# A change to a kernel

A Trainium2 kernel in Tile. Each change is traced through the code before it is run; then its result is given, and at the end why.

## The inputs

From the reference program:

~~~python
D_MODEL = 1024
BATCH = 1
SEQ = 1024
DEPTH = 1
CHUNK = 64
A_HEADS = 8
A_DK = 128
A_DV = 128
A_CONV = 4
A_W = A_HEADS * A_DV
B_HEADS = 16
B_DH = 64
B_W = B_HEADS * B_DH
B_PREV_CHUNKS = 8
B_MAX_REL = 256
B_REL_SIZE = CHUNK - 1 + B_MAX_REL + 1
D_FF = 2816
FFN_CONV = 3
N_BRANCHES = 2
IN_SPLITS = (3 * A_W, 4 * A_W, 4 * A_W + A_HEADS, 4 * A_W + 2 * A_HEADS,
             4 * A_W + 2 * A_HEADS + B_W, 4 * A_W + 2 * A_HEADS + 2 * B_W,
             4 * A_W + 2 * A_HEADS + 3 * B_W)
IN_COLS = 4 * A_W + 2 * A_HEADS + 3 * B_W + N_BRANCHES * D_MODEL
DEEPNORM_ALPHA = (2.0 * DEPTH) ** 0.25
DEEPNORM_BETA = (8.0 * DEPTH) ** -0.25
LN_EPS = 1e-5
RMS_EPS = 1e-6
L2_EPS = 1e-6
NEG_INF = -1e30
kernel_name = "hybrid_deltanet_bandattn_convffn_deepnorm_adaln"
_drawn_inputs = setup_inputs
def setup_inputs(seed: int = 0) -> dict:
    key = jax.random.key(seed)
    ks = jax.random.split(key, 24)
    def nrm(k, shape, scale):
        return jax.random.normal(k, shape, jnp.float32) * scale
    L = DEPTH
    x = nrm(ks[0], (BATCH, SEQ, D_MODEL), 1.0)
    c = nrm(ks[1], (BATCH, D_MODEL), 1.0)
    w_ada = nrm(ks[2], (L, D_MODEL, 6 * D_MODEL), D_MODEL ** -0.5)
    b_ada = nrm(ks[3], (L, 6 * D_MODEL), 0.02)
    w_in = nrm(ks[4], (L, D_MODEL, IN_COLS), D_MODEL ** -0.5)
    b_gate = nrm(ks[5], (L, N_BRANCHES * D_MODEL), 0.1)
    conv_a = nrm(ks[6], (L, A_CONV, 3 * A_W), A_CONV ** -0.5)
    a_log = jnp.log(jax.random.uniform(ks[7], (L, A_HEADS), jnp.float32, minval=1.0, maxval=16.0))
    dt = jnp.exp(jax.random.uniform(ks[8], (L, A_HEADS), jnp.float32,
                                    minval=math.log(1e-3), maxval=math.log(1e-1)))
    dt_bias = dt + jnp.log(-jnp.expm1(-dt))
    norm_a = 1.0 + nrm(ks[9], (L, A_DV), 0.05)
    rel_bias = nrm(ks[10], (L, B_HEADS, B_REL_SIZE), 0.2)
    w_branch_a = nrm(ks[11], (L, A_W, D_MODEL), A_W ** -0.5)
    w_branch_b = nrm(ks[12], (L, B_W, D_MODEL), B_W ** -0.5)
    w_o = nrm(ks[13], (L, D_MODEL, D_MODEL), DEEPNORM_BETA * D_MODEL ** -0.5)
    ln1_g = 1.0 + nrm(ks[14], (L, D_MODEL), 0.05)
    ln1_b = nrm(ks[15], (L, D_MODEL), 0.02)
    w_up = nrm(ks[16], (L, D_MODEL, 2 * D_FF), D_MODEL ** -0.5)
    conv_ffn = nrm(ks[17], (L, FFN_CONV, 2 * D_FF), FFN_CONV ** -0.5)
    b_conv_ffn = nrm(ks[18], (L, 2 * D_FF), 0.02)
    w_down = nrm(ks[19], (L, D_FF, D_MODEL), DEEPNORM_BETA * D_FF ** -0.5)
    ln2_g = 1.0 + nrm(ks[20], (L, D_MODEL), 0.05)
    ln2_b = nrm(ks[21], (L, D_MODEL), 0.02)
    return {"x": x, "c": c, "w_ada": w_ada, "b_ada": b_ada, "w_in": w_in, "b_gate": b_gate,
            "conv_a": conv_a, "a_log": a_log, "dt_bias": dt_bias, "norm_a": norm_a,
            "rel_bias": rel_bias, "w_branch_a": w_branch_a, "w_branch_b": w_branch_b, "w_o": w_o,
            "ln1_g": ln1_g, "ln1_b": ln1_b, "w_up": w_up, "conv_ffn": conv_ffn,
            "b_conv_ffn": b_conv_ffn, "w_down": w_down, "ln2_g": ln2_g, "ln2_b": ln2_b}
def setup_inputs(seed=0):
    import zlib
    import numpy as np
    out = dict(_drawn_inputs(seed))
    spreads = {}
    factors = {'b_ada': 3.365,
     'b_gate': 8.0,
     'norm_a': 6.548,
     'rel_bias': 8.0,
     'ln1_b': 2.762,
     'b_conv_ffn': 8.0,
     'ln2_b': 2.756}
    for name, (base, spread) in spreads.items():
        noise = np.random.default_rng([zlib.crc32(name.encode()), seed]).standard_normal(out[name].shape)
        drawn = base * np.exp(spread * noise) if base else spread * noise
        out[name] = __import__('jax').numpy.asarray(drawn.astype(out[name].dtype))
    for name, factor in factors.items():
        out[name] = (out[name] * factor).astype(out[name].dtype)
    return out
~~~

## The kernel

This version passes the check below. Parts that the changes do not touch are left out, as marked.

~~~python
import math
from contextlib import ExitStack, contextmanager, nullcontext
import concourse.bass as bass
import concourse.tile as tile
from concourse import mybir
from concourse.masks import make_identity
from concourse._compat import with_exitstack
F32 = mybir.dt.float32
F32R = mybir.dt.float32r
AF = mybir.ActivationFunctionType
ALU = mybir.AluOpType
AX = mybir.AxisListType
PSUM = bass.MemoryType.PSUM
DRAM = bass.MemoryType.DRAM
P = 128
S = 1024
D = 1024
NK = 8
NT = 8
HA = 8
HB = 16
ALPHA = 2.0 ** 0.25
LN_EPS = 1e-5
RMS_EPS = 1e-6
L2_EPS = 1e-6
NEG = -1e30
PF = 0
PC = 2000
NB = {}
RB = 3
WB = 3
H0 = 1
LAG0 = 2
PTR = 0
G0 = 3
HM = 3
GA = (3, 2, 2, 2, 2, 2, 1)
INV0, INV00, INVS, OUT0, OUTS, TAIL0 = 38,180,14,14,8,10
WA, WB0 = 9, 10
EP = (4,12)
OL = (1,3,5)
EPP = 1
POM = 1
PO = ((1, 5, 2, 3, 7, 6, 4), (1, 5, 2, 3, 7, 6, 4))
ED = ((4,0),(5,0),(5,1),(6,0))
MS = 6
LP = (2,14)
TS = (0,1,2)
PL = (0,1,2,3)
XM = (0,2,4,6,7)
XP = (0,2)
_T, _E0, _E1 = ([f"{n}{i}" for i in range(m)] for n, m in (("T", 4), ("A", 7), ("B", 7)))
def _at(group, step_, n, first=0):
    return tuple((group, first + step_ * i) for i in range(n))
OB = (*_T, *_E0[0::2], *_E1[0:4], *_at("GO", 1024, 4))
MA = (_E1[5], _E1[6], _E0[1], _E0[3], _E0[5], "GT", "SA", "SB")
AT = {
# ... lines 58 to 63 left out
    "one": _at("C", 0, 1, 736),
    "tmp": tuple(_T), "dT": _at("G", 0, 1), "fa": _at("G", 0, 1, 1024), "dd": _at("G", 0, 1, 2048),
    "xt": _at("G", 0, 1, 3072), "zd": _at("G", 0, 1, 3584),
    "ft": _at("F", 256, 2), "pr": _at("F", 256, 2, 512), "gt": _at("GG", 512, 2),
    "vn": _at("V", 128, 3), "sn": _at("V", 128, 3, 384), "jk": _at("V", 0, 1, 768),
    **{n: (_E0[i], _E1[i]) for i, n in enumerate(("y0", "y1", "am", "at", "kd", "vs", "sz"))},
    "smss": _at("SM", 16, 2), "smtail": _at("SM", 4, 2, 32),
    **{"sm" + n: _at("SM", 8, 2, 40 + 16 * i)
# ... lines 72 to 74 left out
    "phx": _at("X", 512, 2), "plx": _at("X", 512, 2, 256),
    "bt": _at("GA", 640, 2), "sb": (*_at("GA", 640, 4, 1280), ("FA", 384)),
    "ot": (("GA", 3840), ("FA", 0)), "mx": _at("FA", 4, 8, 256),
    "gb": _at("GB", 512, 2), "macc": _at("M", 0, 1),
    "st": _at("ST", 12, 2), "mv": _at("ST", 4, 4, 36), "gtb": (_E1[0],),
    "r": (_E1[3], ("GL", 0)), "x1": _at("GL", 1024, 2, 1024),
# ... lines 81 to 94 left out
RINGS = {"d": (0, 1, 2), "c": (3, 4), "m": (5, 6), "i": (7,), "px": (3,), "pm": (4,),
# ... lines 96 to 99 left out
class Pool:
    def __init__(self, pool, bufs):
        self.pool, self.bufs, self.count = pool, bufs, {}
    def tile(self, shape, dtype, *, tag, name, bufs=None):
        n = bufs or self.bufs
        i = self.count.get(tag, 0)
        self.count[tag] = i + 1
        return self.pool.tile(shape, dtype, tag=f"{tag}_{i % n}", name=name, bufs=1)
@contextmanager
def open_pool(tc, name, bufs=1, **kw):
    with tc.tile_pool(name=name, bufs=1, reuse_waits="tile", **kw) as p:
        yield Pool(p, bufs)
# ... lines 112 to 118 left out
):
    nc = tc.nc
    PE, DVE, ACT, POOL, SP = nc.tensor, nc.vector, nc.scalar, nc.gpsimd, nc.sync
    dbg = dbg or {}
    def pool(name, **kw):
        return open_pool(tc, name, **kw)
    def dump(key, src):
        if key in dbg:
            SP.dma_start(dbg[key], src)
    def f(ap):
        return ap.bitcast(F32)
    class Chain:
        def __init__(self, engine, ins):
            self.engine, self.ins = engine, ins
        def __getattr__(self, op):
            def call(*args, **kw):
                with tc.issue_after(self.ins) if self.ins else nullcontext():
                    r = getattr(self.engine, op)(*args, **kw)
                self.ins = r.ins
                return r
            return call
    def split(h, l, src, he, le):
        if he is ACT or isinstance(he, Chain):
            he.copy(h, src)
        else:
            he.tensor_copy(h, src)
        return le.tensor_tensor(l, src, f(h), ALU.subtract).ins
    def load_split(h, l, src, he, le, a=1):
        raw = W.tile([P, 1024], F32, tag="raw", bufs=RB, name=nm("raw"))
        SP.dma_start(raw.rearrange("p (a b) -> p a b", a=a) if a > 1 else raw, src)
        split(h, l, raw, he, le)
    def kview(w, c0, n):
        return w[:, c0:c0 + n].rearrange("(k p) n -> p k n", p=P)
# ... lines 152 to 157 left out
    oa_d = scr.tile([NK, P, S], F32, tag="oa_d", name="oa_d")
    ob_d = scr.tile([NK, P, S], F32, tag="ob_d", name="ob_d")
    x1_d = scr.tile([NT, P, D], F32, tag="x1_d", name="x1_d")
    rel_d = scr.tile([HB, P, 768], F32, tag="rel_d", name="rel_d")
    mod_d = scr.tile([1, 4 * D], F32, tag="mod_d", name="mod_d")
    gcum_d = scr.tile([HA, S], F32, tag="gcum_d", name="gcum_d")
    qk_d = scr.tile([2 * NK, P, S], F32, tag="qk_d", name="qk_d")
    gates_d = scr.tile([2 * NK, P, S], F32, tag="gates_d", name="gates_d")
    ident = cst.tile([P, P], F32, tag="ident", name="ident")
    make_identity(nc, ident)
    mhalf = cst.tile([P, 2 * NT], F32, tag="mhalf", name="mhalf")
    POOL.memset(mhalf, -0.5)
    ones = cst.tile([P, P], F32, tag="ones", name="ones")
    DVE.memset(ones, 1.0)
    VO = {"c": 0, "b_ada": 8, "b_gate": 56, "b_ffn": 72, "conv_a": 116, "norm": 212,
          "ln1g": 213, "ln1b": 221, "conv_f": 229}
    vt = cst.tile([P, 361], F32, tag="vt", name="vt")
    def col(key, i):
        return vt[:, VO[key] + i:VO[key] + i + 1]
    uid = [0]
    def nm(s):
        uid[0] += 1
        return f"{s}_{uid[0]}"
    W = ctx.enter_context(pool("W"))
    hpool = ctx.enter_context(pool("hT"))
    hh = hpool.tile([P, NK, S], F32R, tag="hh", name="hh")
    hl = hpool.tile([P, NK, S], F32R, tag="hl", name="hl")
    slots = ctx.enter_context(pool("slots"))
    banks = ctx.enter_context(tc.tile_pool(name="ps", bufs=1, reuse_waits="tile", space=PSUM))
    turn, groups = {}, {}
    def group(key, slot, n, dtype=F32):
        if slot in ("hh", "hl"):
            groups[key] = hpool.tile([P, n], dtype, tag=slot, name=nm(slot))
        else:
            groups[key] = place(slot, [P, n], dtype, slot)
    def place(at, shape, dtype, name):
        if isinstance(at, str):
            if at[0] == "W":
                i = int(at[1:])
                return W.pool.tile(shape, dtype, tag=f"{('raw', 'wh', 'wl')[i // 3]}_{i % 3}", name=nm(name), bufs=1)
            return slots.tile(shape, dtype, tag=at, name=nm(name))
        v = groups[at[0]][:, at[1]:at[1] + math.prod(shape[1:])]
        if len(shape) == 3:
            v = v.rearrange("p (a b) -> p a b", a=shape[1])
        elif len(shape) == 4:
            v = v.rearrange("p (a b c) -> p a b c", a=shape[1], b=shape[2])
        return v
    def step(ring, seq):
        i = turn.get(ring, 0)
        turn[ring] = i + 1
        return seq[i % len(seq)]
    def ring(key, shape, dtype=F32):
        return place(step(key, AT[key]), shape, dtype, key)
    def pbank(name, ring_):
        b = step("ps_" + ring_, RINGS[ring_])
        return banks.tile([P, 512], F32, tag=f"b{b}", name=name, bufs=1)
    def mtile(name, tag="m"):
        return pbank(name, tag)
    def dhalf(name):
        return pbank(name, "d")
    def wblock(src, a, he=ACT, le=POOL):
        wh = W.tile([P, 1024], F32R, tag="wh", bufs=WB, name=nm("wh"))
        wl = W.tile([P, 1024], F32R, tag="wl", bufs=WB, name=nm("wl"))
        load_split(wh, wl, src, he, le, a)
        return (wh.rearrange("p (a b) -> p a b", a=a), wl.rearrange("p (a b) -> p a b", a=a))
    def mm_fm(ps, w, rh, rl, n, ks=range(NK)):
        wh, wl = w
        for k in ks:
            for a, r in ((wh, rh), (wh, rl), (wl, rh)):
                i = PE.matmul(ps, a[:, k, :], r[k][:, 512 * n:512 * n + 512],
                              start=(k == 0 and a is wh and r is rh),
                              stop=(k == NK - 1 and a is wl))
        return i
# ... lines 231 to 245 left out
    csil = cst.tile([P, NK], F32, tag="csil", name="csil")
    hbg = ring("hbg", [P, 2 * NK])
    def vectors(o, group, eng=SP):
        v = ring("v0", [P, P])
        r = 0
        for s_ in group:
            n = s_.shape[0]
            eng.dma_start(v[r:r + n, :], s_)
            r += n
        pv = pbank(nm("pv"), "px")
        PE.transpose(pv[:, :r], v[:r, :], ident[:r, :r])
        ACT.copy(vt[:, o:o + r], pv[:, :r])
    def rows(v):
        return v.rearrange("(r p) -> r p", p=P)
# ... lines 260 to 262 left out
    GC = 7 * D + 2 * HA
    one = ring("one", [P, 1])
# ... lines 265 to 276 left out
    def ab_weights():
        raw = ring("rab", [P, NK, 16])
        SP.dma_start(raw, kview(w_in2, 4 * D, 16))
        wab = ring("wab", [P, NK, 32], F32R)
        split(wab[:, :, 0:16], wab[:, :, 16:32], raw, DVE, DVE)
        al = ring("al", [P, HA])
        dtb = ring("dtb", [P, HA])
        SP.dma_start(al, a_log.partition_broadcast(P).rearrange("p o h -> p (o h)"))
        SP.dma_start(dtb, dt_bias.partition_broadcast(P).rearrange("p o h -> p (o h)"))
        ACT.activation(al, al, AF.Exp)
        return wab, al, dtb
    def ada_cols(j, n):
        kk = NK // 2 // n
# ... lines 290 to 295 left out
        acc = ring(f"acc{n - 1}", [P, 2, n * P])
# ... lines 297 to 305 left out
    def load_x(j):
        xj = ring("xj", [P, NT, P])
        mark0["x"] = SP.dma_start(xj, x2[:, j * P:j * P + P].rearrange("(t p) n -> p t n", p=P)).ins
        return xj
    LEAD, LAG = 2, LAG0
    first = {"k": (D, "d", "d"), "g": (GC, "m", "m"), "q": (0, "d", "i")}
    wfirst, pend = {}, {}
    def first_weights(m):
        wfirst[m] = wblock(kview(w_in2, first[m][0], P), NK, ACT, DVE)
    def dense_chunk(k):
        for m in first:
            if m not in pend:
                pend[m] = [pbank(nm("pfirst"), r) for r in first[m][1:]]
            for n in range(2):
                mark0["mm"] = mm_fm(pend[m][n], wfirst[m], hhk, hlk, n, [k]).ins
# ... lines 321 to 324 left out
    for j in range(NK):
# ... lines 326 to 332 left out
        for n in range(2):
            N = slice(512 * n, 512 * n + 512)
# ... lines 335 to 361 left out
    for n in range(2):
        N = slice(512 * n, 512 * n + 512)
        ps = pbank(nm("pabt"), ("pm", "px")[n])[0:32, :]
# ... lines 365 to 373 left out
    def t8(name):
        t_ = work[:, 64 * len(used):64 * len(used) + 64]
        used.append(name)
        return t_.rearrange("p (h t) -> p h t", h=HA)
# ... lines 378 to 386 left out
    ACT.activation(e, e, AF.Exp, scale=-1.0)
# ... lines 388 to 408 left out
    gt = work[0:64, 0:P]
# ... lines 410 to 417 left out
    dt_, dd = ring("dT", [P, NT, P]), ring("dd", [P, NT, P])
    xt, zd = ring("xt", [P, NT, 64]), ring("zd", [P, NT, 64])
    for z_ in (dt_, dd, xt, zd):
        POOL.memset(z_, 0.0)
    B = [slice(32 * i, 32 * i + 32) for i in range(4)]
    def big(name):
        return ring(name if name in ("y0", "y1", "am", "at", "kd", "vs", "sz") else "tmp", [P, NT, P])
    def flat(t_):
        return t_.rearrange("p t d -> p (t d)")
    def mbank(name, tag="m"):
        return mtile(nm(name), tag).rearrange("p (t d) -> p t d", t=4)
    def sm(name, n=NT):
        return ring("sm" + name, [P, n])
    def rsq(v, key, n=NT):
        r_ = sm("r" + key, n)
        POOL.tensor_tensor(r_, v, mhalf[:, 0:n], ALU.pow)
        return r_
    class Lane:
        def __init__(self):
            self.pinned = False
        def __getattr__(self, op):
            def call(*args, **kw):
                r = getattr(PE, op)(*args, **kw)
                return tc.keep_in_program_order(r) if self.pinned else r
            return call
    lane = Lane()
    def project(ps, w, n):
        for k in range(NK):
            for a, r in ((w[0], hhk), (w[0], hlk), (w[1], hhk)):
                lane.matmul(ps, a[:, k, :], r[k][:, 512 * n:512 * n + 512],
                            start=(k == 0 and a is w[0] and r is hhk),
                            stop=(k == NK - 1 and a is w[1]))
                yield 1
    def halves(name, col0, use, ready=None):
        w = None if ready else wblock(kview(w_in2, col0, P), NK)
        for n in range(2):
            ps = ready[n] if ready else dhalf(nm(name))
            if not ready:
                yield from project(ps, w, n)
            use(n, slice(512 * n, 512 * n + 512), ps)
    class Conv:
        def __init__(self, h, m):
            self.ti = m * NK + h
            self.ready = pend.pop("qkv"[m], None) if h == 0 else None
            self.w = None if self.ready else wblock(kview(w_in2, self.ti * P, P), NK)
            self.y = big(f"y{m}")
            self.tail = sm("tail", 3)
# ... lines 465 to 484 left out
    def sumsq(dst, src, junk=None):
        if junk is None:
            junk = ring("jk", [P, P])
        ACT.activation(junk, src, AF.Square, accum_out=dst)
    def decay(h, c):
        gb = c["gb"] = big("gb")
        SP.dma_start(flat(gb),
                     gcum_d[h:h + 1, :].partition_broadcast(P).rearrange("p o s -> p (o s)"))
        mm = c["mm"] = big("mm")
        DVE.tensor_tensor(mm, gb, gc[:, h, :].unsqueeze(2).to_broadcast([P, NT, P]),
                          ALU.subtract)
        ACT.activation(flat(mm), flat(mm), AF.Abs)
        ACT.activation(flat(mm), flat(mm), AF.Exp, scale=-1.0)
        ACT.activation(flat(gb), flat(gb), AF.Exp)
        egl = c["egl"] = sm("egl")
        DVE.tensor_copy(egl, gb[:, :, P - 1])
    def keys(h, c, g):
        kT, kd, ss = c["kT"], c["kd"], c["ss"]
        pk = mbank("pk")
        for t in range(4):
            lane.transpose(pk[:, t, :], kT[:, 4 * g + t, :], ident)
        for t in range(4):
            u = 4 * g + t
            sumsq(ss[:, u:u + 1], pk[:, t, :])
        for t in range(4):
            u = 4 * g + t
            DVE.tensor_scalar(kd[:, u, :], pk[:, t, :], c["mm"][:, u, P - 1:P], None, ALU.mult)
    def rates(h, c):
        kss = sm("kss")
        DVE.tensor_scalar(kss, c["ss"][:, 0:NT], L2_EPS, None, ALU.add)
        rk = rsq(kss, "k")
        bk = c["bk"] = sm("bk")
        DVE.tensor_tensor(bk, rk, beta[:, h, :], ALU.mult)
        bkk = c["bkk"] = sm("bkk")
        DVE.tensor_tensor(bkk, bk, rk, ALU.mult)
        nbe = c["nbe"] = sm("nbe")
        DVE.scalar_tensor_tensor(nbe, bkk, -1.0, eg[:, h, :], ALU.mult, ALU.mult)
    def gram(h, c, g):
        kT, am = c["kT"], c["am"]
        pk = mbank("pkk")
        for t in range(4):
            lane.matmul(pk[:, t, :], kT[:, 4 * g + t, :], kT[:, 4 * g + t, :],
                        start=True, stop=True)
        for t in range(4):
            u = 4 * g + t
            DVE.scalar_tensor_tensor(am[:, u, :], pk[:, t, :], c["bkk"][:, u:u + 1],
                                     c["mm"][:, u, :], ALU.mult, ALU.mult)
    def blocks_out(h, c):
        am, mm = c["am"], c["mm"]
        fa_d = scr.tile([4, NT, 32, 32], F32, tag="fa_d", bufs=2, name=nm("fa_d"))
# ... lines 535 to 544 left out
    def scores(h, c, g):
        G = slice(4 * g, 4 * g + 4)
        pk = mbank("pkq")
        for t in range(4):
            lane.matmul(pk[:, t, :], c["kT"][:, 4 * g + t, :], c["qT"][:, 4 * g + t, :],
                        start=True, stop=True)
        DVE.tensor_tensor(c["at"][:, G, :], pk, c["mm"][:, G, :], ALU.mult)
    def queries(h, c, g):
        pk = mbank("pq")
        for t in range(4):
            lane.transpose(pk[:, t, :], c["qT"][:, 4 * g + t, :], ident)
        for t in range(4):
            u = NT + 4 * g + t
            sumsq(c["ss"][:, u:u + 1], pk[:, t, :], pk[:, t, :])
    def values(h, c, g):
        pv = mbank("pv")
        for t in range(4):
            lane.transpose(pv[:, t, :], c["vT"][:, 4 * g + t, :], ident)
        for t in range(4):
            u = 4 * g + t
            ACT.activation(c["vs"][:, u, :], pv[:, t, :], AF.Copy, scale=c["bk"][:, u:u + 1])
    def feed(h, n_gates, mods):
        c = cs[h]
# ... lines 568 to 581 left out
        c["vT"] = v.y
        mod = mod_rows(mods[0]) if mods else iter(())
        next(mod, None)
        yield from v.half(0)
        c["am"] = big("am")
        for g in range(2):
            gram(h, c, g)
            yield 4
        blocks_out(h, c)
        if h == 0:
            for key in ("kT", "qT"):
                dump(key, flat(c[key]))
        yield from v.half(1)
        if h == 0:
            dump("vT", flat(c["vT"]))
        c["at"] = big("at")
        for g in range(2):
            scores(h, c, g)
            yield 4
        c["sz"], szw = big("sz"), wblock(kview(w_in2, 3 * D + h * P, P), NK)
        if mods[1:]:
            run(mod)
            mod = mod_rows(mods[1])
            next(mod)
        for n in range(2):
            ps = dhalf(nm("pz"))
            yield from project(ps, szw, n)
            ACT.activation(flat(c["sz"])[:, 512 * n:512 * n + 512], ps, AF.Silu)
            if n == 0:
                for g in range(2):
                    queries(h, c, g)
                    yield 2
                eq = c["eq"] = sm("eq")
                DVE.tensor_scalar(eq, c["ss"][:, NT:], P * RMS_EPS, P * RMS_EPS * L2_EPS, ALU.mult, ALU.add)
                POOL.tensor_tensor(flat(c["qT"]), flat(c["qT"]), flat(c["gb"]), ALU.mult)
        c["vs"] = big("vs")
        for g in range(2):
            values(h, c, g)
            yield 2
        run(mod)
        for i in range(n_gates + 1):
            if i == (h == 1):
                with tc.high_priority(offset=PF):
                    stage_solve(h, c)
            if i < n_gates:
                yield from gate_block(next(gates))
    def stage_solve(h, c):
        fa = c["fa"]
        ft = ring("ft", [P, 8, 32])
        POOL.tensor_copy(ft, tt0)
        for i in range(1, 32):
            pr = ring("pr", [P, 8, 32])
            DVE.tensor_tensor(pr[:, :, 0:i + 1], ft[:, :, 0:i + 1],
                              fa[:, i:i + 1, 0:i + 1].to_broadcast([P, 8, i + 1]), ALU.mult)
            DVE.tensor_reduce(ft[:, :, i:i + 1], pr[:, :, 0:i + 1], AX.X, ALU.add, negate=True)
        fr = ring("pr", [P, 8, 32])
        DVE.transpose(fr.rearrange("p c j -> p (c j)"), ft.rearrange("p c j -> p (c j)"))
        for b in (1, 3, 0, 2):
            for q in range(4):
                dst = dd[B[b], :, 32 * b + 8 * q:32 * b + 8 * q + 8]
                s_ = fr[B[q], :, 8 * b:8 * b + 8].rearrange("p c t -> p t c")
                if q % 2:
                    ACT.copy(dst, s_)
                else:
                    DVE.tensor_copy(dst, s_)
        for b in (1, 3, 0, 2):
            DVE.transpose(dt_[B[b], :, B[b]], dd[B[b], :, B[b]])
    def stage_inverse(h, c):
        am = c["am"]
        B0, B1, B2, B3 = B
        lo_, hi_ = slice(0, 64), slice(64, P)
        def ibank(name, n):
            return mtile(nm(name), "i")[:, 0:NT * n].rearrange("p (t d) -> p t d", t=NT)
        px_ = ibank("pxt", 64)
        for u in range(NT):
            for i, j, o in ((B0, B1, slice(0, 32)), (B2, B3, slice(32, 64))):
                lane.matmul(px_[i, u, o], am[:, u, i], dt_[:, u, j], start=True, stop=True)
        ACT.activation(xt[B0, :, 0:32], px_[B0, :, 0:32], AF.Copy, scale=-1.0)
        ACT.activation(xt[B2, :, 32:64], px_[B2, :, 32:64], AF.Copy, scale=-1.0)
        for b in (B2, B3):
            POOL.tensor_copy(am[b, :, b], dt_[b, :, b])
        POOL.memset(am[B1, :, B0], 0.0)
        POOL.memset(am[B3, :, B2], 0.0)
        for b in (B0, B1):
            POOL.tensor_copy(am[b, :, b], dt_[b, :, b])
        yield
        py = ibank("py", 32)
        for u in range(NT):
            lane.matmul(py[B2, u, :], dd[:, u, B2], xt[:, u, 32:64], start=True, stop=True)
            lane.matmul(py[B0, u, :], dd[:, u, B0], xt[:, u, 0:32], start=True, stop=True)
            lane.matmul(py[B1, u, :], xt[:, u, 0:32], dd[:, u, B0], start=True, stop=True)
        DVE.tensor_copy(am[B2, :, B3], py[B2])
        DVE.tensor_copy(dd[B1, :, B0], py[B1])
        ACT.copy(am[B0, :, B1], py[B0])
        yield
        pz = ibank("pzz", 64)
        for u in range(NT):
            lane.matmul(pz[lo_, u], am[:, u, lo_], am[:, u, hi_], start=True, stop=True)
        ACT.activation(zd[lo_], pz[lo_], AF.Copy, scale=-1.0)
        POOL.memset(am[hi_, :, lo_], 0.0)
        yield
        pT = ibank("pT", 64)
        for u in range(NT):
            lane.matmul(pT[lo_, u], dd[:, u, lo_], zd[:, u], start=True, stop=True)
        DVE.tensor_copy(am[lo_, :, hi_], pT[lo_])
        yield
    def stage_chain(h, c):
        kT, qT, kd, vs, am, at = (c[k] for k in ("kT", "qT", "kd", "vs", "am", "at"))
        st_ = None
        so = c["so"] = sm("so")
        for t in range(NT):
            if t:
                pks = mtile(nm("pks"), "c")
                lane.matmul(pks[:, 0:P], kT[:, t, :], st_, start=True, stop=True)
                DVE.scalar_tensor_tensor(vs[:, t, :], pks[:, 0:P], c["nbe"][:, t:t + 1],
                                         vs[:, t, :], ALU.mult, ALU.add)
                yield
            pv = mtile(nm("pvn"), "c")
            lane.matmul(pv[:, 0:P], am[:, t, :], vs[:, t, :], start=True, stop=True)
            vn = ring("vn", [P, P])
            ACT.copy(vn, pv[:, 0:P])
            yield
            if t < NT - 1:
                pu = mtile(nm("pu"), "c")
                lane.matmul(pu[:, 0:P], kd[:, t, :], vn, start=True, stop=True)
                sn = ring("sn", [P, P])
                if t == 0:
                    DVE.tensor_copy(sn, pu[:, 0:P])
                else:
                    DVE.scalar_tensor_tensor(sn, st_, c["egl"][:, t:t + 1], pu[:, 0:P],
                                             ALU.mult, ALU.add)
            po = mtile(nm("po"), "c")
            lane.matmul(po[:, 0:P], at[:, t, :], vn, start=True, stop=(t == 0))
            if t:
                lane.matmul(po[:, 0:P], qT[:, t, :], st_, start=False, stop=True)
            ACT.copy(at[:, t, :], po[:, 0:P])
            sumsq(so[:, t:t + 1], po[:, 0:P], po[:, 0:P])
            st_ = sn
            yield
    def stage_out(h, c):
        at, sz, so = c["at"], c["sz"], c["so"]
# ... lines 723 to 727 left out
        for g in range(2):
            pt_ = mbank("pt", "c")
            for t in range(4):
                lane.transpose(pt_[:, t, :], at[:, 4 * g + t, :], ident)
            szg = flat(sz)[:, 512 * g:512 * g + 512]
            DVE.scalar_tensor_tensor(szg, flat(pt_), col("norm", 0), szg,
# ... lines 734 to 740 left out
        if h == 0:
            dump("oa0", flat(sz))
    Q0 = 4 * D + 2 * HA
    def qk_block(i):
        def use(n, N, ps):
            gt_ = ring("gt", [P, 512])
            ACT.copy(gt_, ps)
            SP.dma_start(qk_d[i][:, N], gt_)
        return halves("pqk", Q0 + i * P, use)
    def late_qk_block(i):
        w = wblock(kview(w_in2, Q0 + i * P, P), NK)
        raw = W.tile([P, S], F32, tag="raw", bufs=RB, name=nm("raw"))
        for n in range(2):
            ps = pbank(nm("pqk"), "qkv")
            mm_fm(ps, w, hhk, hlk, n)
            N = slice(512 * n, 512 * n + 512)
            ACT.copy(raw[:, N], ps)
            SP.dma_start(qk_d[i][:, N], raw[:, N])
    def gate_block(j):
        if isinstance(j, tuple):
            return qk_block(j[0])
        def use(n, N, ps):
            gt_ = ring("gt", [P, 512])
            ACT.activation(gt_, ps, AF.Tanh, bias=hbg[:, j:j + 1], scale=0.5)
            SP.dma_start(gates_d[j][:, N], gt_)
        return halves("pgt", GC + j * P, use, pend.pop("g", None))
    def mod_rows(cb):
        C = slice(2 * D + 512 * cb, 2 * D + 512 * cb + 512)
        acc = ring("gt", [P, 512])
        for k0 in range(0, NK, 2):
            rv = W.tile([P, 2, 512], F32, tag="raw", bufs=RB, name=nm("raw"))
            SP.dma_start(rv, w_ada2[k0 * P:(k0 + 2) * P, C].rearrange("(k p) n -> p k n", p=P))
            for k in (k0, k0 + 1):
                if k == 0:
                    DVE.tensor_scalar(acc, rv[:, 0, :], csil[:, 0:1], None, ALU.mult)
                else:
                    DVE.scalar_tensor_tensor(acc, rv[:, k - k0, :], csil[:, k:k + 1], acc,
                                             ALU.mult, ALU.add)
        yield
        pr_ = mtile(nm("pmod"), "i")
        lane.matmul(pr_, ones, acc, start=True, stop=True)
        row = ring("gt", [P, 512])[0:1, :]
        SP.dma_start(row, b_ada[:, C])
        DVE.tensor_tensor(row, row, pr_[0:1, :], ALU.add)
        SP.dma_start(mod_d[:, 512 * cb:512 * cb + 512], row)
    cs = [{} for _ in range(HA)]
    gates = iter([*range(1, 2 * NK), *((i,) for i in EP)])
    def run(stream):
        for _ in stream:
            pass
    def wave(stream, offset):
        with tc.high_priority(offset=offset):
            return next(stream, "end") != "end"
    run(gate_block(0))
    run(feed(0, G0, ()))
    lane.pinned = True
    older = None
    for h in range(HA - 1):
        fill, done = feed(h + 1, GA[h], (h, HA - 1)[:1 + (h == HM)]), 0
        total = 4 * 48 + 48 * GA[h] + 32 + 4
        if older is None:
            waves = []
        else:
            waves = [(older, OUT0), (older, OUT0 + OUTS), (older, OUT0 + 2 * OUTS)]
        inv, chain = stage_inverse(h, cs[h]), stage_chain(h, cs[h])
        i0 = INV0 if h else INV00
        waves += [(inv, i0 + INVS * i) for i in range(4)]
        c0 = i0 + 4 * INVS
        gaps = [WB0 if i % 3 == 0 else WA for i in range(22)]
        pos = [sum(gaps[:i]) for i in range(23)]
        waves += [(chain, c0 + (total - TAIL0 - c0) * p / pos[-1]) for p in pos]
        for stream, at_ in waves:
            while done < at_:
                done += next(fill, total)
            wave(stream, PC)
        while wave(chain, PC):
            pass
        if older is not None:
            while wave(older, PC):
                pass
        run(fill)
        older = stage_out(h, cs[h])
    lane.pinned = False
    for stream in (older, stage_inverse(HA - 1, cs[-1]), stage_chain(HA - 1, cs[-1]), stage_out(HA - 1, cs[-1])):
        while wave(stream, PC):
            pass
    def qk_proj(c0, p):
        if (c0 - Q0) // P + p in EP + LP:
            raw = W.tile([P, S], F32, tag="raw", bufs=RB, name=nm("raw"))
            SP.dma_start(raw, qk_d[(c0 - Q0) // P + p])
            for n in range(2):
                yield slice(512 * n, 512 * n + 512), raw[:, 512 * n:512 * n + 512]
            return
        w = wblock(kview(w_in2, c0 + p * P, P), NK)
        halves = []
        for n in range(2):
            ps = pbank(nm("pqk"), "qkv")
            for k in range(NK):
                for a, r in ((w[0], hh), (w[0], hl), (w[1], hh)):
                    PE.matmul(ps, a[:, k, :], r[:, k, 512 * n:512 * n + 512],
                              start=(k == 0 and a is w[0] and r is hh),
                              stop=(k == NK - 1 and a is w[1]))
            yield slice(512 * n, 512 * n + 512), ps
    def v_proj(g):
        w = [wblock(w_in2[4 * P * i:4 * P * i + 4 * P,
# ... lines 846 to 848 left out
        for t in range(NT):
            ps = pbank(nm("pv"), "qkv")
            for k in range(NK):
                wh, wl = w[k // 4]
                for r, a in ((hh, wh), (hh, wl), (hl, wh)):
                    PE.matmul(ps[:, 0:256], r[:, k, t * P:t * P + P], a[:, k % 4, :],
                              start=(k == 0 and r is hh and a is wh),
                              stop=(k == NK - 1 and r is hl))
            for q in range(2):
                dst = vts[q][t // 4][:, t % 4]
                src = ps[:, P * q:P * q + P].rearrange("p (e d) -> p e d", e=2)
                ACT.copy(dst[:, :, 0:64], src)
                DVE.tensor_tensor(dst[:, :, 64:P], src, f(dst[:, :, 0:64]), ALU.subtract)
        return vts
    def attention(h, qs_, khh, kll, vt_, ob):
# ... lines 864 to 870 left out
        for ts in ((0, 1), (2, 3), (4,), (5,), (6,), (7,)) if z else ((0, 1), (2, 3), (4, 5), (6, 7)):
            t0 = ts[0]
            pts = {}
            for t in ts:
                j0 = max(0, t - 4)
                n = (t + 1 - j0) * P
                c0 = 640 - n
                nb = 1 if n <= 512 else 2
                cw = n // nb
                sb = ring("sb", [P, 640])
                mx = ring("mx", [P, 4])
                for i in range(nb):
                    ps = pbank(nm("ps"), "s" + z)
                    for kk in (khh, kll):
                        PE.matmul(ps[:, 0:cw], qs_[:, t * P:t * P + P],
                                  kk[:, j0 * P + i * cw:j0 * P + (i + 1) * cw],
                                  start=(kk is khh), stop=(kk is kll))
                    DVE.tensor_tensor_reduce(
                        sb[:, i * cw:(i + 1) * cw], ps[:, 0:cw],
                        bt[:, c0 + i * cw:c0 + (i + 1) * cw], -1.0,
                        3.0e38 if i == 0 else mx[:, 0:1], ALU.add, ALU.min,
                        mx[:, i:i + 1])
                ACT.activation(sb[:, 0:n], sb[:, 0:n], AF.Exp, bias=mx[:, nb - 1:nb], scale=-1.0,
                               accum_out=mx[:, 2:3])
                DVE.reciprocal(mx[:, 3:4], mx[:, 2:3])
                POOL.tensor_scalar(sb[:, 0:n], sb[:, 0:n], mx[:, 3:4], 0.0, ALU.mult, ALU.add)
                pts[t] = (j0, sb)
            blocks = [(j, t) for j in range(max(0, t0 - 4), ts[-1] + 1) for t in ts if t - 4 <= j <= t]
            js = sorted(set(j for j, _ in blocks),
                        key=lambda j: -sum(1 for b in blocks if b[0] == j))
            blocks.sort(key=lambda b: (-js.index(b[0]), b[1]))
            pieces = [[ring("ph" + z, [P, 8, P], F32R), ring("pl" + z, [P, 8, P], F32R)]]
            if len(blocks) > 8:
                pieces.append([ring("phx", [P, 2, P], F32R), ring("plx", [P, 2, P], F32R)])
            for b0 in range(0, len(blocks), 4):
                bl = blocks[b0:b0 + 4]
                pp = pbank(nm("pp"), "pt" + z).rearrange("p (b q) -> p b q", b=4)[:, 0:len(bl), :]
                for i, (j, t) in enumerate(bl):
                    j0, sb = pts[t]
                    PE.transpose(pp[:, i, :], sb[:, (j - j0) * P:(j - j0) * P + P], ident)
                ph, pl = pieces[b0 // 8]
                B = slice(b0 % 8, b0 % 8 + len(bl))
                ACT.copy(ph[:, B, :], pp)
                DVE.tensor_tensor(pl[:, B, :], pp, f(ph[:, B, :]), ALU.subtract)
            po = pbank(nm("po"), "po")
            for ji, j in enumerate(js):
# ... lines 917 to 922 left out
                for pi in ((0, 1), (1, 0))[ji == len(js) - 1 and POM]:
                    m = 64 if pi and POM else P
                    PE.matmul(po[0:m, q0:q0 + n], w[:, 0:m], pm[pi], start=(ji == 0 and pi == 0),
                              stop=(ji == len(js) - 1 and pi == 1 - POM))
            a0, b0 = 64 * e, 64 - 64 * e
            n = P * len(ts)
            tmp = ring("ot", [P, 256])[:, 0:n]
            ACT.copy(tmp[a0:a0 + 64, :], po[b0:b0 + 64, 0:n])
            DVE.tensor_tensor(ob[a0:a0 + 64, P * t0:P * t0 + n], po[a0:a0 + 64, 0:n],
                              tmp[a0:a0 + 64, :], ALU.add)
    group("GA", "G", 4096)
    group("FA", "FT", 1024)
    group("X", _E1[4], 1024, F32R)
    vts = None
    for p in range(HB // 2):
# ... lines 938 to 942 left out
        for sl, ps in qk_proj(Q0, p):
# ... lines 944 to 948 left out
        for sl, ps in qk_proj(Q0 + D, p):
            for e in range(2):
                E = slice(64 * e, 64 * e + 64)
                for d_ in (64 * e, 64 - 64 * e):
                    ACT.copy(kh_[e][d_:d_ + 64, sl], ps[E, :])
                    (POOL if p + NK in EP + LP and (EPP == 2 or EPP == 1 and d_ == 64 * e) else DVE).tensor_tensor(
                        kl_[e][d_:d_ + 64, sl], ps[E, :], f(kh_[e][E, sl]), ALU.subtract)
# ... lines 956 to 976 left out
    for br in range(2):
# ... lines 978 to 981 left out
        for j in range(NK):
            w = wblock(kview(wbr[br], j * P, P), NK)
            for n in range(2):
                N = slice(512 * n, 512 * n + 512)
                ps = pbank(nm("pbr"), "ab"[br])
                for k in range(NK):
                    for a, r in ((w[0], rh), (w[0], rl), (w[1], rh)):
                        PE.matmul(ps, a[:, k, :], r[k][:, N],
                                  start=(k == 0 and a is w[0] and r is rh),
                                  stop=(k == NK - 1 and a is w[1]))
                gt_ = ma[j][:, N] if br == 0 else ring("gb", [P, 512])
                SP.dma_start(gt_, gates_d[br * NK + j][:, N])
                if br == 0:
                    DVE.scalar_tensor_tensor(gt_, gt_, 1.0, ps, ALU.add, ALU.mult)
                else:
                    DVE.scalar_tensor_tensor(gt_, gt_, 1.0, ps, ALU.add, ALU.mult)
                    POOL.tensor_tensor(gt_, gt_, ma[j][:, N], ALU.add)
                    T4 = slice(4 * n, 4 * n + 4)
                    split(mh[:, T4, j, :], ml[:, T4, j, :],
                          gt_.rearrange("p (t q) -> p t q", t=4), ACT, DVE)
                    if "merged" in dbg:
                        SP.dma_start(dbg["merged"][j * P:j * P + P, N], gt_)
            if br == 0:
                for k in {5: (0, 1), 6: (2, 3, 4), 7: (5, 6, 7)}.get(j, ()):
                    load_split(obh[k], obl[k], ob_d[k], ACT, DVE)
            if br == 1 and (j % 2 == 1 or j == NK - 1):
                for k in ([j // 2] if j < NK - 1 else range(3, NK)):
                    at_ = MA[2 * k:2 * k + 2] if k < 4 else OB[2 * k - 8:2 * k - 6]
                    a, b = (place(o, [P, D], F32R, "wo") for o in at_)
                    load_split(a, b, w_o2[k * P:k * P + P, :], ACT, DVE)
                    wo.append((a, b))
    def bcast(key, src):
        t_ = ring(key, [P, D])
        SP.dma_start(t_, src.partition_broadcast(P).rearrange("p o n -> p (o n)"))
        return t_
    mark = {}
    def stats(halves):
        st_ = ring("st", [P, 2, 6])
        for i, v in enumerate(halves):
            DVE.bn_stats(st_[:, i, :], v)
        mv = ring("mv", [P, 4])
        DVE.bn_aggr(mv[:, 0:2], st_)
        mark["stats"] = DVE.tensor_scalar(mv[:, 2:3], mv[:, 1:2], LN_EPS, None, ALU.add).ins
        mark["pow"] = POOL.tensor_tensor(mv[:, 2:3], mv[:, 2:3], mhalf[:, 0:1], ALU.pow).ins
        return mv
    def norm(r, n_out, cuts):
        mv = stats([r[:, 0:512], r[:, 512:1024]])
        mark["norm"] = DVE.scalar_tensor_tensor(mv[:, 3:4], mv[:, 0:1], -1.0, mv[:, 2:3],
                                                ALU.mult, ALU.mult).ins
        for N in cuts:
            mark["rows"] = ACT.activation(n_out[:, N], r[:, N], AF.Identity, bias=mv[:, 3:4], scale=mv[:, 2:3]).ins
    group("GL", "G", 4096)
    gtb = bcast("gtb", mod_d[:, 0:D])
    DVE.tensor_scalar(gtb, gtb, 0.5, None, ALU.mult)
    def mix(t):
        ps = [pbank(nm("pwo"), "wo") for _ in range(2)]
        for n_, k in [(n, k) for n in ((0,), (1,)) for k in range(NK)] if t >= MS else [((0, 1), k) for k in range(NK)]:
            for a, b in ((mh, 0), (mh, 1), (ml, 0)):
                for n in n_:
                    PE.matmul(ps[n], a[:, t, k, :], wo[k][b][:, 512 * n:512 * n + 512],
                              start=(k == 0 and a is mh and b == 0),
                              stop=(k == NK - 1 and a is ml))
        return ps
    ps, nxt = mix(0), mix(1)
    mrow = ring("macc", [P, P])[0:16, :]
    SP.dma_start(mrow, mod_d[:, D:3 * D].rearrange("o (r p) -> (o r) p", p=P))
    pmr = pbank("pmr", "t")
    PE.transpose(pmr[:, 0:16], mrow, ident[0:16, 0:16])
    aff = cst.tile([P, 24], F32, tag="aff", name="aff")
    g1f, b1f, s1 = aff[:, 0:8], aff[:, 8:16], aff[:, 16:24]
# ... lines 1052 to 1056 left out
    for key, slot in (("TE", "FT"), ("TO", "B4"), ("UE", "B1"), ("UO", "B2")):
        group(key, slot, 1024)
    def features(h32, r, g, act=ACT):
        pn = pbank(nm("pn"), "t")
        for q in range(4 * g, 4 * g + 4):
            mark["mm"] = PE.transpose(pn[:, q % 4 * P:(q % 4 + 1) * P], r[:, q * P:(q + 1) * P], ident).ins
        for q in range(4 * g, 4 * g + 4):
            act.activation(h32[:, q, :], pn[:, q % 4 * P:(q % 4 + 1) * P], AF.Identity,
                           bias=b1f[:, q:q + 1], scale=g1f[:, q:q + 1])
    def first(t, t1, b12, dve):
        for i, part in enumerate((mh, ml)):
            dve.tensor_tensor(t1, t1 if i else b12, f(part[:, t - 4, 0:4]), ALU.subtract)
    def second(b22, t1, dve):
        return dve.tensor_tensor(ring("t2f", [P, 4, P]), b22, t1, ALU.subtract).ins
    def third(h32, dve):
        dve.tensor_tensor(ring("t3f", [P, 4, P]), h32[:, 4:8], h32[:, 0:4], ALU.subtract)
    for t in range(NT):
# ... lines 1074 to 1078 left out
        for n in range(2):
            N = slice(512 * n, 512 * n + 512)
# ... lines 1081 to 1098 left out
        ps = nxt
    OPS = {1: ("A11", "B11"), 2: ("A12", "B21"), 3: ("S4", "B22"), 4: ("A22", "T4"),
           5: ("S1", "T1"), 6: ("S2", "T2"), 7: ("S3", "T3")}
    ADD, SUB = ALU.add, ALU.subtract
    NP = 22
    g_d = scr.tile([NP, P, S], F32, tag="g_d", name="g_d")
# ... lines 1105 to 1111 left out
    def part(v, T, k0, t0, a):
        return f((mh, ml)[v][:, T + t0:T + t0 + 2, k0 + 2 * a:k0 + 2 * a + 2, :]).rearrange(
            "p t k q -> p k t q")
# ... lines 1115 to 1131 left out
    class Up:
        def __init__(self, p):
            self.p, self.done, self.ps, self.op = p, {}, {}, {}
            self.g, self.v = (ring("wr", [P, NK, P]) for _ in range(2))
            for t_, m in ((self.g, 0), (self.v, 1)):
                SP.dma_start(t_, kview(w_up2, (m * NP + p) * P, P))
            self.s = None
        def sums(self, two, dve=DVE):
            if self.s is None:
                self.s = ring("ws", [P, 4, P])
                dve.tensor_tensor(self.s, self.v[:, 0:4], self.v[:, 4:8], ADD)
                self.two = False
            if two and not self.two:
                dve.tensor_tensor(self.s, self.s, self.g[:, 0:4], SUB)
                self.two = True
            return self.s
# ... lines 1148 to 1166 left out
        def operand(self, n):
            if n not in self.op:
                o = self.op[n] = ring("wop0" if self.p < 2 else "wop", [P, 2, 4, P], F32R)
                split(o[:, 0], o[:, 1], self.source(n), ACT, DVE)
            return self.op[n]
        def product(self, m):
# ... lines 1173 to 1185 left out
            getattr(self, f"after{m}")(ps)
        def row(self, m):
            if self.c[m] is None:
                self.c[m] = ring("cc", [P, S])
            return self.c[m]
        def after1(self, ps):
            self.u = ring("u", [P, 512])
            ACT.copy(self.u, ps)
            self.total()
        def after6(self, ps):
            self.y = ps
            self.total()
        def total(self):
            if hasattr(self, "u") and hasattr(self, "y"):
                self.t = ring("u2", [P, 512])
                DVE.tensor_tensor(self.t, self.y, self.u, ADD)
                for fn in self.done.values():
                    fn()
        def later(self, key, fn):
            if hasattr(self, "t"):
                fn()
            else:
                self.done[key] = fn
        def after5(self, ps):
            self.c5 = ring("c5", [P, 512])
            ACT.copy(self.c5, ps)
        def after7(self, ps):
            o = self.row(1)[:, 512:]
            DVE.tensor_tensor(o, ps, self.c5, ADD)
            self.later(7, lambda: POOL.tensor_tensor(o, o, self.t, ADD))
        def after2(self, ps):
            ACT.copy(self.row(0)[:, 0:512], ps)
        def after3(self, ps):
            self.later(3, lambda: DVE.tensor_tensor(self.row(0)[:, 512:], ps, self.t, ADD))
        def after4(self, ps):
            self.later(4, lambda: DVE.tensor_tensor(self.row(1)[:, 0:512], ps, self.t, ADD))
# ... lines 1222 to 1251 left out
    def halves_of(t, g, src):
        G4 = slice(4 * g, 4 * g + 4)
        return mh[:, t, G4], ml[:, t, G4], src
    def lows(*parts):
        for h, l, src in parts:
            act.copy(h, src)
        for h, l, src in parts:
            dve.tensor_tensor(l, src, f(h), SUB)
    def weight(u, n):
        o = u.op[n] = ring("wop0", [P, 2, 4, P], F32R)
        return o[:, 0], o[:, 1], u.source(n, dve)
# ... lines 1263 to 1301 left out
        def __init__(self, p, h):
            raw_g, raw_w = ring("dgr", [P, 512]), ring("dwr", [P, D])
            SP.dma_start(raw_w, w_down2[p * P:p * P + P, :])
            SP.dma_start(raw_g, g_d[p][:, 512 * h:512 * h + 512])
            self.g = ring("dop", [P, 2, 512], F32R)
            self.w = [ring("dop", [P, D], F32R) for _ in range(2)]
            split(self.g[:, 0], self.g[:, 1], raw_g, ACT, DVE)
            split(*self.w, raw_w, ACT, DVE)
        def add(self, i, ps, ns, first=False, last=False):
            for u, v in ((0, 0), (0, 1), (1, 0)):
                for n in ns:
                    PE.matmul(ps[n], self.g[:, u, i * P:i * P + P], self.w[v][:, 512 * n:512 * n + 512],
                              start=(first and u == 0 and v == 0), stop=(last and u == 1))
    gb2 = None
    HEAD, TAIL = ((2, 2), (4, 1)), (4, 8)
# ... lines 1317 to 1320 left out
        ps = [[pbank(nm("pdn"), "dn") for _ in range(2)] for _ in range(4)]
# ... lines 1322 to 1344 left out
        def cols(n):
            return slice(512 * n, 512 * n + 512)
        def scaled(i, n, dve):
            dve.tensor_tensor(accs_[i][:, cols(n)], ps[i][n], gfb[:, cols(n)], ALU.mult)
        def centre(i, dve):
            a_, x1, mv = accs_[i], x1s[i], ring("mv", [P, 4])
            for n in range(2):
                scaled(i, n, dve)
                dve.tensor_tensor_reduce(a_[:, cols(n)], a_[:, cols(n)], x1[:, cols(n)], 1.0,
                                         mv[:, 0:1] if n else 0.0, ALU.add, ALU.add, mv[:, n:n + 1])
            dve.tensor_scalar(mv[:, 2:3], mv[:, 1:2], -1.0 / D, None, ALU.mult)
            ACT.activation(ring("sq", [P, S]), a_, AF.Square, bias=mv[:, 2:3], accum_out=mv[:, 3:4])
            return mv
        def whiten(i, mv, dve):
            a_ = accs_[i]
            dve.tensor_scalar(mv[:, 3:4], mv[:, 3:4], 1.0 / D, LN_EPS, ALU.mult, ALU.add)
            POOL.tensor_tensor(mv[:, 3:4], mv[:, 3:4], mhalf[:, 0:1], ALU.pow)
            dve.tensor_tensor(mv[:, 2:3], mv[:, 2:3], mv[:, 3:4], ALU.mult)
            ACT.activation(a_, a_, AF.Identity, bias=mv[:, 2:3], scale=mv[:, 3:4])
        def affine(i, dve):
            a_ = accs_[i]
            for n in range(2):
                for v, op in zip(gb2, (ALU.mult, ALU.add)):
                    dve.tensor_tensor(a_[:, cols(n)], a_[:, cols(n)], v[:, cols(n)], op)
            t = 4 * h + i
            SP.dma_start(out2[t * P:t * P + P, :], a_)
# ... lines 1371 to 1394 left out
def prep(inputs):
    import numpy as np
    r = dict(inputs)
    r["rel_bias"] = np.ascontiguousarray(
        np.pad(np.asarray(inputs["rel_bias"])[:, :, ::-1], ((0, 0), (0, 0), (383, 64)), mode="edge"))
    return r
_INS = ['x', 'c', 'w_ada', 'b_ada', 'w_in', 'b_gate', 'conv_a', 'a_log', 'dt_bias', 'norm_a',
        'rel_bias', 'w_branch_a', 'w_branch_b', 'w_o', 'ln1_g', 'ln1_b', 'w_up', 'conv_ffn',
        'b_conv_ffn', 'w_down', 'ln2_g', 'ln2_b']
_OUTS = [((1, 1024, 1024), 'float32')]
def kernel(**inputs):
# ... lines 1406 to 1413 left out
    for name in _INS:
        a = _np.ascontiguousarray(inputs[name])
        arrays[f"in_{name}_dram"] = a
        args.append(nc.dram_tensor(f"in_{name}_dram", a.shape, _mybir.dt.from_np(a.dtype), kind="ExternalInput").ap())
    for i, (shape, dtype) in enumerate(_OUTS):
        dt = _mybir.dt.from_np(_np.dtype(dtype))
        args.append(nc.dram_tensor(f"out_{i}_dram", shape, dt, kind="ExternalOutput").ap())
# ... lines 1421 to 1426 left out
~~~

## The check

Each version is built for the chip and then run in the instruction-level simulator with its race detector on. The run must end, and the outputs must be finite and agree with the reference within bounds. A version can fail by a data race, a semaphore race, a deadlock, NaN or inf, wrong values, a read of memory that it has not written, or a refusal by the build. The simulator fills memory that was never written with NaN and refuses most reads of bytes that still belong to an earlier tile. Tile gives a tile its slot at its first write; tiles of one tag take their slots in the order in which the code first writes them, while other ready work may be reordered; a deadlock over slots is found when the kernel is built.

## Change 1, to the kernel above

~~~diff
--- before.py
+++ after.py
@@ -882,8 +882,9 @@
                 for i in range(nb):
                     ps = pbank(nm("ps"), "s" + z)
                     for kk in (khh, kll):
-                        PE.matmul(ps[:, 0:cw], qs_[:, t * P:t * P + P],
-                                  kk[:, j0 * P + i * cw:j0 * P + (i + 1) * cw],
+                        q = slice(0, 64) if kk is khh else slice(64, 128)
+                        PE.matmul(ps[:, 0:cw], qs_[q, t * P:t * P + P],
+                                  kk[q, j0 * P + i * cw:j0 * P + (i + 1) * cw],
                                   start=(kk is khh), stop=(kk is kll))
                     DVE.tensor_tensor_reduce(
                         sb[:, i * cw:(i + 1) * cw], ps[:, 0:cw],
~~~

### Trace

1. The diff has one hunk, in `attention`, inside `for kk in (khh, kll)`. It adds `q = slice(0, 64) if kk is khh else slice(64, 128)` and applies `q` to the partition dim of both `qs_` and `kk`. The output `ps[:, 0:cw]`, its bank from `pbank(nm("ps"), "s" + z)`, the flags, `sb`, `mx` and `bt` are unchanged. No tag, ring or semaphore is added.

2. Names and shapes. `q` is bound before both uses. Later `for q in ...` loops belong to other functions, and `q0` is another name. The printed part of `attention` reads no outer `q`; lines 864 to 870 and 917 to 922 are left out. The stationary operand becomes `[64, 128]` and the moving one `[64, cw]`, so the contraction sizes agree at 64. Start partitions 0 and 64 are legal row positions. The output still covers 128 partitions.

3. First trip, t = 0: `j0 = 0`, `n = 128`, `nb = 1`, `cw = 128`. The matmul for `khh` uses partitions 0..63 with `start=True, stop=False`. The one for `kll` uses 64..127 with `start=False, stop=True`. Middle trip, t = 3: `n = 512`, `nb = 1`, `cw = 512`, which is 2 KiB, one whole bank. Last trip, t = 7: `j0 = 3`, `n = 640`, `nb = 2`, `cw = 320`, so two banks each receive such a pair. Column bounds are as before, with the last end at 3*128 + 640 = 1024. Nothing leaves the tile.

4. Are the bytes read ones that were written? The two copies `kh_[e][d_:d_ + 64, sl]` cover `d_` = 0 and 64 for either `e`, and the `kl_` writes do the same. Each half now read was therefore filled. The writes of `qs_` are left out (lines 944 to 948); the earlier matmul read all 128 of its partitions, and the new slices are a subset. No new unwritten read appears.

5. What orders the two matmuls in the array? Before, each had 128 rows and occupied every row group. Now the first occupies row groups 0 and 1, and the second row groups 2 and 3. The Trainium skill on TensorE says that matmuls placed in distinct row groups run concurrently, starting about 4 ns apart; the second load of weights does not conflict with the first's rows either. Program order of start and end therefore does not keep their streaming apart.

6. Do they share a PSUM bank? Both write `ps[:, 0:cw]`, the same tile and the same columns in all four quadrants. The Trainium skill on PSUM says that different row tiles cannot access one bank at the same time, that software must synchronize them, and that such a pair on one bank and quadrant raises `PSUM_COLLISION` at four or more fp32 columns. Here there are 128 to 512 columns.

7. Does anything close this? Both instructions are on `PE`, and Tile orders two TensorE instructions by queue alone, which is insufficient across row tiles. No wait or other engine's access lies between the two. `DVE.tensor_tensor_reduce` reads only after the pair. The first collision candidate is the very first block of the first head, and it recurs in every block. The question ends as a finding: an unordered bank conflict.

8. Values as well. `khh` and `kll` hold the same head's high and low parts on both halves, so the old pair summed each row of `qs_` against high plus low keys. The new pair drops rows 64..127 against `khh` and rows 0..63 against `kll`. If `qs_` holds the high and low query parts in its halves, at least the cross corrections go; if the halves swap with `e` as the destinations `64 * e` and `64 - 64 * e` do for keys, one head loses its high-by-high term. The hidden query lines decide how large the error is, but it would surface only in the final comparison.

9. Accumulation bits. `start=True` writes all 128 output partitions and `cw` columns, and the second matmul names the same ones, so an ordered execution would add correctly. The bits raise no separate fault.

10. Weighing: the build should accept the operands, and slots and semaphores are unchanged, so no deadlock is expected. The bank conflict is present on every trip and is met during the run; the wrong scores are met later, at the comparison. The forecast is a data race from two row tiles in one PSUM bank, with wrong values as the alternative if the detector treats queue order as sufficient.

Verdict before the run: it fails with a data race (chance of passing: 4 in 100).

### Result

The version failed with a data race.

~~~text
PsumBankConflict: PSUM bank conflict (core 0): PE WRITE(ps_848_7619) and the earlier PE WRITE(ps_848_7619) both use PSUM bank 6, partitions 0-31, and nothing orders them: the earlier instruction is PE instruction #3952 and engine PE is only synchronized with PE instructions through #3927. PSUM collision: two Tensor Engine matmuls from different row tiles (stationary operands at SBUF partitions 0 and 64, tiling mode 64x128) write the same PSUM bank quadrant (partitions 0-127 and 0-127) without ordering. The PE array runs different row tiles of one tiling mode concurrently; on trn2 this is NRT error 1004 (PSUM_COLLISION) at 4 or more fp32 columns per matmul and silently wrong sums at 1-2 columns.
Prior Instruction I-7620 :  PE Matmult wait:S[Activation_49]>=789 out=[dt.float32@ps_848_7619_set:[[512, 128], [1, 128]]] in=[dt.float32r@kh_833_7475_set:[[1024, 64], [1, 128]], dt.float32r@qs_831_7473_set:[[1024, 64], [1, 128]]] start_tensor_calc=True stop_tensor_calc=False tile_size=(64, 128) tile_position=(0, 0)  update:S[PE_49]++1
Current Instruction I-7621 :  PE Matmult wait:S[DVE_49]>=1451 out=[dt.float32@ps_848_7619_set:[[512, 128], [1, 128]]] in=[dt.float32r@kl_835_7477_set+65536:[[1024, 64], [1, 128]], dt.float32r@qs_831_7473_set+65536:[[1024, 64], [1, 128]]] start_tensor_calc=False stop_tensor_calc=True tile_size=(64, 128) tile_position=(64, 0)  update:S[PE_49]++1
~~~

## Trying a fix

Steps 5 to 7 found this: I-7620 (`khh`, start partition 0) and I-7621 (`kll`, start partition 64) write bank 6 from different row tiles, unordered. The repair needs separate groups per row tile, each taking both key parts, which also restores step 8's dropped products.

~~~diff
--- before.py
+++ after.py
@@ -881,12 +881,17 @@
                 mx = ring("mx", [P, 4])
                 for i in range(nb):
-                    ps = pbank(nm("ps"), "s" + z)
-                    for kk in (khh, kll):
-                        q = slice(0, 64) if kk is khh else slice(64, 128)
-                        PE.matmul(ps[:, 0:cw], qs_[q, t * P:t * P + P],
-                                  kk[q, j0 * P + i * cw:j0 * P + (i + 1) * cw],
-                                  start=(kk is khh), stop=(kk is kll))
+                    sc = sb[:, i * cw:(i + 1) * cw]
+                    for q in (slice(0, 64), slice(64, 128)):
+                        ps = pbank(nm("ps"), "s" + z)
+                        for kk in (khh, kll):
+                            PE.matmul(ps[:, 0:cw], qs_[q, t * P:t * P + P],
+                                      kk[q, j0 * P + i * cw:j0 * P + (i + 1) * cw],
+                                      start=(kk is khh), stop=(kk is kll))
+                        if q.start == 0:
+                            ACT.copy(sc, ps[:, 0:cw])
+                        else:
+                            DVE.tensor_tensor(sc, ps[:, 0:cw], sc, ALU.add)
                     DVE.tensor_tensor_reduce(
-                        sb[:, i * cw:(i + 1) * cw], ps[:, 0:cw],
+                        sc, sc,
                         bt[:, c0 + i * cw:c0 + (i + 1) * cw], -1.0,
                         3.0e38 if i == 0 else mx[:, 0:1], ALU.add, ALU.min,
~~~

Each PSUM tile now receives one row tile only, so queue order suffices inside it. A reused bank waits for its ACT or DVE reader, which waited for the matmuls, even if the hidden ring holds one bank. Both halves meet both key parts, so the four products return. The remaining risks are the doubled bank turns on hidden rings and the extra ACT write of `sb`; neither holds a slot across a later request. Chance of passing: 88 in 100.

The patched version passed the check.

The pass confirms that no race is left once each row tile has its own PSUM tile. This cures the fault; the patched version was not run on a chip. It keeps 64-row matmuls but gives up pairing each key part with one half: four matmuls, an `ACT.copy` and a `DVE.tensor_tensor` per block.

## Why change 1 failed

The rule is the Trainium skill's on PSUM: different row tiles may not access one bank at the same time, and software must order them. Before the change each matmul filled all 128 rows, so there were no separate row tiles and queue order was enough. A chip would be harmed too: the same page reports measured error 1004 at four or more columns; this kernel itself was not run on one.

The trace in hindsight. The cause named is the real one. Steps 5 to 7 decided it, and the pass bears them out.

Step 7 has one false phrase: "No wait or other engine's access lies between the two". I-7621 carries `wait:S[DVE_49]>=1451`; it just does not order I-7620. The trip sizes hold: t = 0 gives 128 columns, as the message prints, t = 3 gives 512, and t = 7 gives 640 as two of 320.

Step 8's second fault, the dropped products, rests on left-out query lines for its size, and no run took it to a comparison. The patched version does not have it, since each half of `qs_` meets both `khh` and `kll`. Its pass therefore does not tell whether the dropped products alone would have failed. The runs settle that the build accepts 64-row operands at start partitions 0 and 64.

To carry over. When a change slices the contraction rows of matmuls that accumulate into one PSUM tile, check the start partitions of the operands: different row tiles of one tiling mode writing one bank and quadrant need a real wait or an explicit drain between them, or a bank each, since TensorE queue order does not keep them apart.
